# Start-up and final write-out of the block kernel: first weight and input loads, split of the first RMSNorm's squares between engines, and unrolled output loops

A Trainium2 kernel in raw Bass, reviewed for correctness before it was run.

## The reference

~~~python
import jax, jax.numpy as jnp
from jax import lax
import numpy as np
D_MODEL = 2048
BATCH = 1
SEQ = 512
DEPTH = 1
CHUNK = 64
HEAD_DIM = 64
SWA_Q_HEADS = D_MODEL // 128
SWA_KV_HEADS = SWA_Q_HEADS // 4
SWA_WINDOW = 128
SWA_WINDOW_CHUNKS = SWA_WINDOW // CHUNK
SB_HEADS = D_MODEL // 128
SB_BLOCK = 128
N_MEM = 256
X_HEADS = 4
X_HEAD_DIM = 128
FFN_HIDDEN = -(-8 * D_MODEL // 768) * 256
ROPE_THETA = 10000.0
NORM_EPS = 1e-6
NEG_INF = -1e30
SWA_Q_W = SWA_Q_HEADS * HEAD_DIM
SWA_KV_W = SWA_KV_HEADS * HEAD_DIM
SB_W = SB_HEADS * HEAD_DIM
IN_SPLITS = (SWA_Q_W, SWA_Q_W + SWA_KV_W, SWA_Q_W + 2 * SWA_KV_W,
             SWA_Q_W + 2 * SWA_KV_W + SB_W, SWA_Q_W + 2 * SWA_KV_W + 2 * SB_W)
IN_WIDTH = SWA_Q_W + 2 * SWA_KV_W + 3 * SB_W
kernel_name = "hybrid_swa_sink_stickbreaking_gated_block"
def rmsnorm(x, g):
    xf = x.astype(jnp.float32)
    y = xf * lax.rsqrt(jnp.mean(xf * xf, axis=-1, keepdims=True) + NORM_EPS)
    return (y * g.astype(jnp.float32)).astype(x.dtype)
def rope(x, pos):
    half = x.shape[-1] // 2
    inv = ROPE_THETA ** (-jnp.arange(half, dtype=jnp.float32) / half)
    ang = pos.astype(jnp.float32)[..., None] * inv
    cos = jnp.cos(ang)[:, :, None, :]
    sin = jnp.sin(ang)[:, :, None, :]
    x1 = x[..., :half].astype(jnp.float32)
    x2 = x[..., half:].astype(jnp.float32)
    out = jnp.concatenate([x1 * cos - x2 * sin, x2 * cos + x1 * sin], axis=-1)
    return out.astype(x.dtype)
def swa_sink_attention(q, k, v, sinks):
    B, S, HQ, d = q.shape
    HKV = k.shape[2]
    G = HQ // HKV
    NC = S // CHUNK
    qc = q.reshape(B, NC, CHUNK, HKV, G, d)
    kc = k.reshape(B, NC, CHUNK, HKV, d)
    vc = v.reshape(B, NC, CHUNK, HKV, d)
    def band(t):
        parts = [jnp.pad(t, ((0, 0), (w, 0), (0, 0), (0, 0), (0, 0)))[:, :NC]
                 for w in range(SWA_WINDOW_CHUNKS - 1, -1, -1)]
        return jnp.concatenate(parts, axis=2)
    kb, vb = band(kc), band(vc)
    key_chunk = (jnp.arange(NC)[:, None] - (SWA_WINDOW_CHUNKS - 1)
                 + jnp.arange(SWA_WINDOW_CHUNKS * CHUNK)[None, :] // CHUNK)
    valid = key_chunk >= 0
    s = jnp.einsum('bnqkgd,bnskd->bnkgqs', qc, kb).astype(jnp.float32) * (d ** -0.5)
    s = jnp.where(valid[None, :, None, None, None, :], s, NEG_INF)
    sink = sinks.astype(jnp.float32).reshape(HKV, G)[None, None, :, :, None, None]
    m = jnp.maximum(jnp.max(s, axis=-1, keepdims=True), sink)
    p = jnp.exp(s - m)
    p = p / (jnp.sum(p, axis=-1, keepdims=True) + jnp.exp(sink - m))
    o = jnp.einsum('bnkgqs,bnskd->bnqkgd', p.astype(v.dtype), vb)
    return o.reshape(B, S, HQ * d)
def stick_breaking_attention(q, k, v):
    B, S, H, d = q.shape
    NB = S // SB_BLOCK
    qb = q.reshape(B, NB, SB_BLOCK, H, d).transpose(1, 0, 2, 3, 4)
    key_pos = jnp.arange(S)
    def block(args):
        qi, i = args
        q_pos = i * SB_BLOCK + jnp.arange(SB_BLOCK)
        z = jnp.einsum('bthd,bshd->bhts', qi, k).astype(jnp.float32) * (d ** -0.5)
        causal = key_pos[None, :] < q_pos[:, None]
        log_beta = jax.nn.log_sigmoid(z)
        log_1mb = jnp.where(causal, jax.nn.log_sigmoid(-z), 0.0)
        tail = lax.cumsum(log_1mb, axis=3, reverse=True) - log_1mb
        a = jnp.where(causal, jnp.exp(log_beta + tail), 0.0)
        return jnp.einsum('bhts,bshd->bthd', a.astype(v.dtype), v)
    o = lax.map(block, (qb, jnp.arange(NB)))
    return o.transpose(1, 0, 2, 3, 4).reshape(B, S, H * d)
def memory_cross_attention(h, mem_n, w_xq, w_xkv, w_xo):
    B, S, _ = h.shape
    M = mem_n.shape[1]
    q = (h @ w_xq).reshape(B, S, X_HEADS, X_HEAD_DIM)
    kv = (mem_n @ w_xkv).reshape(B, M, 2, X_HEADS, X_HEAD_DIM)
    k, v = kv[:, :, 0], kv[:, :, 1]
    s = jnp.einsum('bqhd,bmhd->bhqm', q, k).astype(jnp.float32) * (X_HEAD_DIM ** -0.5)
    p = jax.nn.softmax(s, axis=-1).astype(v.dtype)
    o = jnp.einsum('bhqm,bmhd->bqhd', p, v).reshape(B, S, X_HEADS * X_HEAD_DIM)
    return o @ w_xo
def swiglu(h, w_gu, w_down):
    g, u = jnp.split(h @ w_gu, 2, axis=-1)
    return (jax.nn.silu(g) * u) @ w_down
def setup_inputs(seed: int = 0) -> dict:
    key = jax.random.key(seed)
    ks = jax.random.split(key, 24)
    f32 = jnp.float32
    def w(k, shape, fan_in):
        return jax.random.normal(k, shape, f32) * (fan_in ** -0.5)
    def gain(k, shape):
        return 1.0 + 0.02 * jax.random.normal(k, shape, f32)
    x = jax.random.normal(ks[0], (BATCH, SEQ, D_MODEL), f32)
    mem = jax.random.normal(ks[1], (BATCH, N_MEM, D_MODEL), f32)
    offset = jax.random.randint(ks[2], (BATCH, 1), 0, 4096, dtype=jnp.int32)
    positions = (jnp.arange(SEQ, dtype=jnp.int32)[None, :] + offset).astype(jnp.int32)
    return {
        "x": x,
        "mem": mem,
        "positions": positions,
        "norm_mix_g": gain(ks[3], (DEPTH, D_MODEL)),
        "w_in": w(ks[4], (DEPTH, D_MODEL, IN_WIDTH), D_MODEL),
        "sinks": 0.5 * jax.random.normal(ks[5], (DEPTH, SWA_Q_HEADS), f32),
        "w_branch_a": w(ks[6], (DEPTH, SWA_Q_W, D_MODEL), SWA_Q_W),
        "w_branch_b": w(ks[7], (DEPTH, SB_W, D_MODEL), SB_W),
        "w_gate": w(ks[8], (DEPTH, D_MODEL, 2 * D_MODEL), D_MODEL),
        "b_gate": 0.02 * jax.random.normal(ks[9], (DEPTH, 2 * D_MODEL), f32),
        "w_out": w(ks[10], (DEPTH, D_MODEL, D_MODEL), D_MODEL),
        "norm_cross_g": gain(ks[11], (DEPTH, D_MODEL)),
        "norm_mem_g": gain(ks[12], (DEPTH, D_MODEL)),
        "w_xq": w(ks[13], (DEPTH, D_MODEL, X_HEADS * X_HEAD_DIM), D_MODEL),
        "w_xkv": w(ks[14], (DEPTH, D_MODEL, 2 * X_HEADS * X_HEAD_DIM), D_MODEL),
        "w_xo": w(ks[15], (DEPTH, X_HEADS * X_HEAD_DIM, D_MODEL), X_HEADS * X_HEAD_DIM),
        "norm_ffn_g": gain(ks[16], (DEPTH, D_MODEL)),
        "w_gu": w(ks[17], (DEPTH, D_MODEL, 2 * FFN_HIDDEN), D_MODEL),
        "w_down": w(ks[18], (DEPTH, FFN_HIDDEN, D_MODEL), FFN_HIDDEN),
        "final_norm_g": gain(ks[19], (D_MODEL,)),
    }
def reference(x, mem, positions, norm_mix_g, w_in, sinks, w_branch_a, w_branch_b,
              w_gate, b_gate, w_out, norm_cross_g, norm_mem_g, w_xq, w_xkv, w_xo,
              norm_ffn_g, w_gu, w_down, final_norm_g):
    B, S, D = x.shape
    for l in range(DEPTH):
        h = rmsnorm(x, norm_mix_g[l])
        proj = h @ w_in[l]
        q_a, k_a, v_a, q_b, k_b, v_b = jnp.split(proj, IN_SPLITS, axis=-1)
        q_a = rope(q_a.reshape(B, S, SWA_Q_HEADS, HEAD_DIM), positions)
        k_a = rope(k_a.reshape(B, S, SWA_KV_HEADS, HEAD_DIM), positions)
        v_a = v_a.reshape(B, S, SWA_KV_HEADS, HEAD_DIM)
        o_a = swa_sink_attention(q_a, k_a, v_a, sinks[l])
        o_b = stick_breaking_attention(q_b.reshape(B, S, SB_HEADS, HEAD_DIM),
                                       k_b.reshape(B, S, SB_HEADS, HEAD_DIM),
                                       v_b.reshape(B, S, SB_HEADS, HEAD_DIM))
        y_a = o_a @ w_branch_a[l]
        y_b = o_b @ w_branch_b[l]
        gates = jax.nn.sigmoid(h @ w_gate[l] + b_gate[l]).reshape(B, S, 2, D)
        x = x + (gates[:, :, 0] * y_a + gates[:, :, 1] * y_b) @ w_out[l]
        hc = rmsnorm(x, norm_cross_g[l])
        mem_n = rmsnorm(mem, norm_mem_g[l])
        x = x + memory_cross_attention(hc, mem_n, w_xq[l], w_xkv[l], w_xo[l])
        hf = rmsnorm(x, norm_ffn_g[l])
        x = x + swiglu(hf, w_gu[l], w_down[l])
    return rmsnorm(x, final_norm_g)
_drawn_inputs = setup_inputs
def setup_inputs(seed=0):
    import zlib
    import numpy as np
    out = dict(_drawn_inputs(seed))
    spreads = {}
    factors = {'norm_mix_g': 6.066,
     'sinks': 8.0,
     'b_gate': 8.0,
     'norm_cross_g': 8.0,
     'norm_mem_g': 8.0,
     'norm_ffn_g': 4.146,
     'final_norm_g': 2.915}
    for name, (base, spread) in spreads.items():
        noise = np.random.default_rng([zlib.crc32(name.encode()), seed]).standard_normal(out[name].shape)
        drawn = base * np.exp(spread * noise) if base else spread * noise
        out[name] = __import__('jax').numpy.asarray(drawn.astype(out[name].dtype))
    for name, factor in factors.items():
        out[name] = (out[name] * factor).astype(out[name].dtype)
    return out
~~~

## The kernel before

This version passed the check below.

Parts that the change does not touch are left out, as marked.

~~~python
import numpy as np
from contextlib import ExitStack, contextmanager
import concourse.bass as bass
from concourse import mybir
P = 128
D = 2048
S = 512
KT = D // P
HD = 64
HALF = HD // 2
SWA_HEADS, SWA_KV = D // 128, D // 128 // 4
SWA_W, KV_W = SWA_HEADS * HD, SWA_KV * HD
SB_W = (D // 128) * HD
PAIRS = SB_W // P
MIX_KT = SB_W // P
NM = 256
XH, XD = 4, 128
FFN = -(-8 * D // 768) * 256
UK = 8
RING = 4
AHEAD = RING - 1
GROUP = 4
GROUPS = FFN // P // GROUP
X_TILES = 2
CHUNK = 64
EPS = 1e-6
NEG = -1e30
ROPE_THETA = 10000.0
QT = S // P
U_SB = 0
U_DB = U_SB + PAIRS * 6
U_SWA = U_DB + KT * 3
U_DA = U_SWA + 4 * 2 + PAIRS * 2
U_OUT = U_DA + KT * 3
U_X = U_OUT + KT * 2
U_XO = U_X + 3 * XH * 2
U_FFN = U_XO + KT // 2
FFN_UNITS = GROUP * 4 + KT // 2
UNITS = U_FFN + GROUPS * FFN_UNITS
A_DB = PAIRS * 4
A_SWA = A_DB + KT * 2
A_DA = A_SWA + 4 + PAIRS
A_OUT = A_DA + KT * 2
A_X = A_OUT + KT * 2
A_XO = A_X + 3 * XH + 2
A_FFN = A_XO + KT
A_END = A_FFN + GROUPS * (GROUP * 2 + KT)
G_MIX, G_CROSS, G_MEM, G_FFN, G_FINAL = (KT * n for n in range(5))
B_GATE = 5 * KT
SINK = B_GATE + 2 * KT
PARAMS = SINK + SWA_HEADS
SB_OFF = (0, 512, 1024, 896)
SB_LEN = tuple(S - P * j for j in range(QT))
SB_COLS = sum(SB_LEN)
ROUND = float(3 << 22)
TWO_PI = (6.28125, 0.0019350051879882812, float(2 * np.pi - 6.28125 - 0.0019350051879882812))
PI_DOWN = 3.1415925
MERGED_EARLY = 6
POOL_TILES = (1, 3, 5, 7, 9, 11)
OTHER_TILES = tuple(m for m in range(KT) if m not in POOL_TILES)
class Tally:
    def __init__(self, n=0):
        self.n, self.loops = n, []
    def at(self, k=0):
        v = self.n + k
        for i, stride in self.loops:
            v = i * stride + v
        return v
    def add(self, k=1):
        self.n += k
@contextmanager
def repeat(eng, times, strides):
    with eng.Fori(0, times) as i:
        began = [(t, t.n, s) for t, s in strides]
        for t, s in strides:
            t.loops.append((i, s))
        yield i
        for t, n, s in began:
            assert t.n - n == s, (t.n - n, s)
            t.n = n + s * times
            t.loops.pop()
def block_kernel(nc, w, xT, memT, params, rope_const, pos, out):
    F32, F32R, BF16, I32 = mybir.dt.float32, mybir.dt.float32r, mybir.dt.bfloat16, mybir.dt.int32
    ALU, ACT, AX = mybir.AluOpType, mybir.ActivationFunctionType, mybir.AxisListType
    ctx = ExitStack()
    with ctx:
        def sb(name, shape, dt, stack=ctx):
            return stack.enter_context(nc.sbuf_tensor(name, shape, dt))
        def sem(name):
            return ctx.enter_context(nc.semaphore(name))
        stat_x = sb("stat_x", [P, 3, 4], F32)
        par = sb("par", [P, PARAMS], F32)
        rc = sb("rc", [P, 2], F32)
        ident = sb("ident", [P, P], F32)
# ... lines 95 to 97 left out
        eps_t = sb("eps_t", [P, 1], F32)
        rstd = sb("rstd", [P, S], F32)
        sq_sum = sb("sq_sum", [P, S], F32)
        act_hi = sb("act_hi", [P, KT, S], F32R)
        act_lo = sb("act_lo", [P, KT, S], F32R)
        raw = sb("raw", [P, RING, UK * P], F32)
        w_hi = sb("w_hi", [P, RING, UK * P], F32R)
        w_lo = sb("w_lo", [P, RING, UK * P], F32R)
        with ExitStack() as a:
            x = sb("x", [P, KT, S], F32, a)
        o_hi = sb("o_hi", [P, MIX_KT, S], F32R)
        o_lo = sb("o_lo", [P, MIX_KT, S], F32R)
        with ExitStack() as a:
            sb_mask = sb("sb_mask", [P, SB_COLS], BF16, a)
            zb = [sb(f"zb{n}", [P, SB_COLS], F32, a) for n in range(2)]
# ... lines 113 to 118 left out
        vt = rb = sq_sum
        with ExitStack() as a:
            merged = sb("merged", [P, KT, S], F32, a)
        act2_hi = sb("act2_hi", [P, UK, S], F32R)
        act2_lo = sb("act2_lo", [P, UK, S], F32R)
        with ExitStack() as a:
            cos_t = sb("cos_t", [P, S], F32, a)
            sin_t = sb("sin_t", [P, S], F32, a)
# ... lines 127 to 135 left out
        qx = sb("qx", [P, XH, S], F32)
        with ExitStack() as a:
            mem = sb("mem", [P, KT, NM], F32, a)
        with ExitStack() as a:
            kx = sb("kx", [P, XH, NM], F32, a)
            vx = sb("vx", [P, 2, XH * XD], F32, a)
            s_x = sb("s_x", [P, 4, NM], F32, a)
            pt_x = sb("pt_x", [P, 2, S], F32, a)
        with ExitStack() as a:
            gt = sb("gt", [P, S], F32, a)
            sg = sb("sg", [P, S], F32, a)
        va_t = tuple(s_a[:, 2 * n:2 * n + 2, :].rearrange("p a b -> p (a b)") for n in range(2))
        gate_b, gate_a = (scaled, vt), (ra, rb)
        sq_half = scaled
        square_tmp = (gt, sg)
        acc = [ctx.enter_context(nc.psum_tensor(f"acc{n}", [P, S], F32)) for n in range(2)]
        ps = [ctx.enter_context(nc.psum_tensor(f"ps{n}", [P, 3 * S], F32)) for n in range(2)]
        raw_in = [sem(f"raw_in{n}") for n in range(RING)]
        hi_done, lo_done = sem("hi_done"), sem("lo_done")
        unit_done = sem("unit_done")
        half_done = sem("half_done")
        acc_free = sem("acc_free")
        par_in, pos_in, mem_in = sem("par_in"), sem("pos_in"), sem("mem_in")
        x_in = [sem(f"x_in{n}") for n in range(KT // X_TILES)]
        const_ready, const_r_ready = sem("const_ready"), sem("const_r_ready")
        half_squared, half_summed = sem("half_squared"), sem("half_summed")
        h_hi, h_lo = sem("h_hi"), sem("h_lo")
        mg_hi, mg_lo = sem("mg_hi"), sem("mg_lo")
# ... lines 164 to 181 left out
        s_done, max_ready, exp_ready, prob_ready = (sem(n) for n in ("s_done", "max_ready", "exp_ready", "prob_ready"))
        ptr_done, pt_ready = sem("ptr_done"), sem("pt_ready")
        hid_hi = sem("hid_hi")
        hid_lo = sem("hid_lo")
        gain_ready, out_ready, stored = sem("gain_ready"), sem("out_ready"), sem("stored")
        act_step, dve_step = sem("act_step"), sem("dve_step")
        def act_tile(k):
            return act_hi[:, k, :], act_lo[:, k, :]
        def hc_tile(k):
            return act_tile(k) if k < UK else (act2_hi[:, k - UK, :], act2_lo[:, k - UK, :])
        def o_tile(k):
            return o_hi[:, k, :], o_lo[:, k, :]
        def act2_tile(k):
            return act2_hi[:, k, :], act2_lo[:, k, :]
        mem_hi_v = act_hi[:, UK:KT, :].rearrange("p a (b n) -> p (a b) n", n=NM)
        mem_lo_v = act_lo[:, UK:KT, :].rearrange("p a (b n) -> p (a b) n", n=NM)
        def mem_tile(k):
            return mem_hi_v[:, k, :], mem_lo_v[:, k, :]
        def f(ap):
            return ap.bitcast(F32)
        block = ctx.enter_context(nc.Block())
        @block.sync
        def _(sp):
            for s in range(RING):
                if s:
                    sp.wait_ge(x_in[2 * s - 1], 16)
                sp.dma_start(raw[:, s, :], w[s, :, :]).then_inc(raw_in[s], 16)
            with sp.Fori(1, UNITS // RING) as i:
                for s in range(RING):
                    sp.wait_ge(lo_done, i * RING + (s - RING + 1))
                    sp.dma_start(raw[:, s, :], w[i * RING + s, :, :]).then_inc(raw_in[s], 16)
            with sp.Fori(0, KT) as m:
                sp.wait_ge(out_ready, m + 1)
                sp.dma_start(out[m, :, :], x[:, m, :]).then_inc(stored, 16)
            sp.wait_ge(stored, 16 * KT)
        @block.gpsimd
        def _(pool):
            step = Tally()
            def link(ins):
                ins.then_inc(sq_ready, 1)
                step.add()
                pool.wait_ge(sq_ready, step.at())
            link(nc.gpsimd.memset(ident[:], 0.0))
            link(nc.gpsimd.affine_select(out=ident[:], in_=ident[:], compare_op=ALU.not_equal, fill=1.0,
                                         base=0, pattern=[[-1, P]], channel_multiplier=1))
            nc.gpsimd.memset(ones[:], 1.0).then_inc(const_ready, 1)
            nc.gpsimd.memset(eps_t[:], EPS).then_inc(const_ready, 1)
            link(nc.gpsimd.memset(zb[0][:, 0:P], 1.0))
            nc.gpsimd.affine_select(out=zb[0][:, 0:P], in_=zb[0][:, 0:P], compare_op=ALU.is_gt, fill=0.0,
                                    base=0, pattern=[[-1, P]], channel_multiplier=1).then_inc(const_ready, 1)
            link(nc.gpsimd.memset(sb_mask[:], 0.0))
            for j in range(QT):
                d = sb_mask[:, SB_OFF[j]:SB_OFF[j] + P]
                last = nc.gpsimd.affine_select(out=d, in_=d, compare_op=ALU.is_gt, fill=NEG, base=0,
                                               pattern=[[1, P]], channel_multiplier=-1)
# ... lines 237 to 240 left out
            link(nc.gpsimd.memset(sq_sum[:], 0.0))
            for m in POOL_TILES:
                pool.wait_ge(x_in[m // X_TILES], 16)
                squares(x[:, m, :], rstd[:], sq_sum[:])
            nc.gpsimd.tensor_copy(sq_sum[:, 0:1], sq_sum[:, 0:1]).then_inc(sq_done, 1)
            pool.wait_ge(acc_free, A_SWA)
# ... lines 247 to 251 left out
            pool.wait_ge(mem_in, 16)
            link(nc.gpsimd.memset(mem_stat[:], 0.0))
            with repeat(pool, KT, [(step, 2)]) as m:
                squares(mem[:, m, :], rstd[:, 0:NM], mem_stat[:])
            nc.gpsimd.tensor_copy(mem_stat[:, 0:1], mem_stat[:, 0:1]).then_inc(sq_done, 1)
            def x_squares(first_out):
                pool.wait_ge(acc_free, first_out + 1)
                link(nc.gpsimd.memset(sq_sum[:], 0.0))
                with repeat(pool, KT, [(step, 2)]) as m:
                    pool.wait_ge(acc_free, m + (first_out + 1))
                    squares(x[:, m, :], rstd[:], sq_sum[:])
                nc.gpsimd.tensor_copy(sq_sum[:, 0:1], sq_sum[:, 0:1]).then_inc(sq_done, 1)
            x_squares(A_OUT + KT)
            pool.wait_ge(acc_free, A_XO + 1)
            link(nc.gpsimd.memset(sq_sum[:], 0.0))
            for m in range(KT):
                pool.wait_ge(cross_squared, m + 1)
                ins = nc.gpsimd.tensor_tensor(sq_sum[:], sq_sum[:], square_tmp[m % 2][:], ALU.add)
                ins.then_inc(cross_summed, 1)
                pool.wait_ge(cross_summed, m + 1)
        @block.scalar
        def _(act):
            act.dma_start(par[:], params).then_inc(par_in, 16)
            def load_x():
                for c in range(KT // X_TILES):
                    part = slice(X_TILES * c, X_TILES * (c + 1))
                    act.dma_start(x[:, part, :], xT[:, part, :]).then_inc(x_in[c], 16)
            load_x()
            hd, step, pair, out_no, tr = Tally(), Tally(), Tally(), Tally(), Tally()
            def link(ins):
                ins.then_inc(act_step, 1)
                step.add()
                act.wait_ge(act_step, step.at())
            converted = Tally()
            def convert():
                s = converted.n % RING
                loop = [(i, st // RING) for i, st in converted.loops]
                turn = converted.n // RING + 1
                for i, st in loop:
                    turn = i * st + turn
                act.wait_ge(raw_in[s], turn * 16)
                if converted.loops or converted.n >= RING:
                    act.wait_ge(unit_done, converted.at(1 - RING))
                nc.scalar.activation(w_hi[:, s, :], raw[:, s, :], ACT.Copy).then_inc(hi_done, 1)
                converted.add()
            def units(n=1):
                for _ in range(n):
                    convert()
            def x_square(m):
                if m in OTHER_TILES:
                    n = OTHER_TILES.index(m)
                    if n >= 2:
                        act.wait_ge(half_summed, n)
                    nc.scalar.activation(pf[n % 2][:, 0:S], x[:, m, :], ACT.Square).then_inc(half_squared, 1)
            convert()
            act.wait_ge(par_in, 16)
            for m in range(KT):
                if m % X_TILES == 0:
                    act.wait_ge(x_in[m // X_TILES], 16)
                nc.scalar.activation(act_hi[:, m, :], x[:, m, :], ACT.Copy,
                                     scale=par[:, G_MIX + m:G_MIX + m + 1]).then_inc(h_hi, 1)
                if m < 12:
                    x_square(m)
                if m in (3, 7):
                    convert()
            for m in range(12, KT):
                x_square(m)
            assert converted.n == AHEAD
            def std(n, bank, dst, width):
                act.wait_ge(stat_done, n)
                if n == 1:
                    act.wait_ge(const_ready, 4)
                nc.scalar.activation(dst[:, 0:width], bank[:, 0:width], ACT.Sqrt, bias=eps_t[:, 0:1],
                                     scale=1.0 / D).then_inc(std_ready, 1)
            def soft(par_):
                act.wait_ge(zb_ready, hd.at(1 + par_))
                link(nc.scalar.activation(pf[par_][:], zb[par_][:], ACT.Abs))
                link(nc.scalar.activation(pf[par_][:], pf[par_][:], ACT.Exp, scale=-1.0))
                nc.scalar.activation(pf[par_][:], pf[par_][:], ACT.Ln, bias=1.0).then_inc(soft_ready, 1)
            def p_high(par_):
                act.wait_ge(p_ready, hd.at(1 + par_))
                nc.scalar.activation(pa_hi[par_][:], pf[par_][:], ACT.Copy).then_inc(p_hi_done, 1)
            def a_high(par_):
                act.wait_ge(u_ready, hd.at(1 + par_))
                nc.scalar.activation(pf[par_][:], zb[par_][:], ACT.Exp).then_inc(a_ready, 1)
                act.wait_ge(a_ready, hd.at(1 + par_))
                nc.scalar.activation(pa_hi[par_][:], pf[par_][:], ACT.Copy).then_inc(a_hi_done, 1)
            def o_high(par_):
                act.wait_ge(pv_done, hd.at(1 + par_))
                rows = slice(HD * par_, HD * par_ + HD)
                nc.scalar.activation(o_hi[rows, pair.at(), :], ps[par_][rows, 0:S], ACT.Copy)\
                    .then_inc(o_hi_done, 1)
# ... lines 344 to 373 left out
            units(2)
            std(1, ps[0], rstd, S)
            units(1)
            qk_high(q_hi)
# ... lines 378 to 380 left out
            out_no.add()
            nc.scalar.preload_act_table_set("natural_log_exp_and_others")
            with repeat(act, (PAIRS - 2) // 2, [(converted, 12), (hd, 4), (step, 8), (pair, 2), (out_no, 8), (tr, 2)]):
                sb_body()
                sb_body()
            sb_body()
            def sigmoid(tile, column):
                read_out()
                nc.scalar.activation(tile[:], tile[:], ACT.Sigmoid, bias=par[:, bass.ds(column, 1)])\
                    .then_inc(sig_ready, 1)
            def gates(tiles_, first, merge=lambda first, n: None):
                def turn(m):
                    units(2)
                    out_no.add(2)
                    for b in range(2):
                        units(2)
                        sigmoid(tiles_[b], m + (b + 2 + first))
                nc.scalar.preload_act_table_set("sigmoid_and_others")
                with repeat(act, (KT // 2 - 1) // 2, [(converted, 12), (out_no, 8)]) as i:
                    turn(i * 4)
                    turn(i * 4 + 2)
# ... lines 402 to 454 left out
            def swa_o(t, hf):
                act.wait_ge(pv_done, 2 * PAIRS + 2 * t + hf + 1)
                for h in range(2):
                    rows = slice(HD * h, HD * h + HD)
                    last = nc.scalar.activation(o_hi[rows, t, 2 * P * hf:2 * P * (hf + 1)],
                                                ps[hf][rows, 2 * S + 2 * P * h:2 * S + 2 * P * (h + 1)], ACT.Copy)
# ... lines 461 to 470 left out
                if t:
                    swa_o(t - 1, 1)
                units()
                swa_exp(t, 1)
                if t < PAIRS - 1:
                    rotate_q(t + 1)
                swa_pt(t, 0)
                units()
                swa_o(t, 0)
                swa_pt(t, 1)
            units()
            swa_o(PAIRS - 1, 1)
            out_no.n = A_DA
            for b in range(2):
                sigmoid(gate_a[b], B_GATE + b)
            swa.n, hd.n = 2 * PAIRS, 4 * PAIRS
            def merged_high(first, n):
                act.wait_ge(unit_done, U_OUT - 2)
                for m in range(first, first + n):
                    act.wait_ge(mix_ready, m + 1)
                    nc.scalar.activation(act_hi[:, m, :], merged[:, m, :], ACT.Copy).then_inc(mg_hi, 1)
            gates(gate_a, B_GATE, merged_high)
            act.wait_ge(unit_done, U_OUT)
            load_x()
            act.dma_start(mem[:], memT).then_inc(mem_in, 16)
            with repeat(act, KT // 4, [(converted, 4)]):
                units(4)
            out_no.add(KT)
            def x_high(dst, m, gain):
                read_out()
                nc.scalar.activation(dst, x[:, m, :], ACT.Copy, scale=par[:, bass.ds(m + gain, 1)])\
                    .then_inc(h_hi, 1)
            for half, dst in ((0, act_hi), (1, act2_hi)):
                with repeat(act, 2, [(converted, 4), (out_no, 4)]) as i:
                    for b in range(4):
                        units()
                        x_high(dst[:, i * 4 + b, :], i * 4 + (b + UK * half), G_CROSS)
            act.wait_ge(unit_done, U_X)
            act.wait_ge(mem_in, 16)
            def mem_high(first, n):
                for m in range(first, first + n):
                    nc.scalar.activation(mem_hi_v[:, m, :], mem[:, m, :], ACT.Copy,
                                         scale=par[:, G_MEM + m:G_MEM + m + 1]).then_inc(mem_hi, 1)
            mem_high(0, KT // 2)
            units()
            mem_high(KT // 2, KT // 2)
            units()
            std(2, ps[0], rstd, S)
            units(2)
            std(3, ps[1], mem_stat, NM)
# ... lines 521 to 562 left out
            def hidden(t, first=False):
                if first:
                    units()
                    std(4, ps[0], rstd, S)
                    units()
                    nc.scalar.preload_act_table_set("sigmoid_and_others")
                else:
                    units(2)
# ... lines 571 to 581 left out
            def ffn(first=0, last=False):
                with repeat(act, GROUP - first, [(converted, 4), (out_no, 2)]) as t:
                    hidden(t + first)
                if last:
# ... lines 586 to 599 left out
            assert converted.n == UNITS
            std(5, ps[1], rstd, S)
        @block.vector
        def _(dve):
# ... lines 604 to 607 left out
                step.add()
                dve.wait_ge(dve_step, step.at())
            def units(n=1):
                for _ in range(n):
                    s = converted.n % RING
                    dve.wait_ge(hi_done, converted.at(1))
                    nc.vector.tensor_tensor(w_lo[:, s, :], raw[:, s, :], f(w_hi[:, s, :]), ALU.subtract)\
                        .then_inc(lo_done, 1)
                    converted.add()
            def output():
                a = acc[out_no.n % 2]
                out_no.add()
                return a
            unit = Tally()
            def rstd_of(n, dst, width):
                dve.wait_ge(std_ready, n)
                nc.vector.reciprocal(dst[:, 0:width], dst[:, 0:width]).then_inc(rstd_ready, 1)
                dve.wait_ge(rstd_ready, n)
            def scale_out(dst, k=2):
                unit.add(k)
                dve.wait_ge(unit_done, unit.at())
                nc.vector.tensor_tensor(dst, output()[:], rstd[:], ALU.mult).then_inc(acc_free, 1)
            nc.vector.memset(stat_x[:, 2, :], 0.0).then_inc(hid_lo, 1)
            for n in range(2):
                nc.vector.memset(stat_x[:, n, :], 0.0).then_inc(ps_free, 1)
            dve.wait_ge(const_ready, 4)
            nc.vector.tensor_copy(ones_r[:], ones[:]).then_inc(const_r_ready, 1)
            nc.vector.tensor_copy(tri_r[:], zb[0][:, 0:P]).then_inc(const_r_ready, 1)
            units(1)
            h = Tally()
            def x_low(dst, hi, m, gain):
                dve.wait_ge(h_hi, h.at(1))
                nc.vector.scalar_tensor_tensor(dst, x[:, m, :], par[:, bass.ds(m + gain, 1)], f(hi),
                                               ALU.mult, ALU.subtract).then_inc(h_lo, 1)
                h.add()
            nc.vector.memset(sq_half[:], 0.0).then_inc(half_summed, 1)
            def add_square(m):
                if m in OTHER_TILES:
                    n = OTHER_TILES.index(m)
                    dve.wait_ge(half_squared, n + 1)
                    dve.wait_ge(half_summed, n + 1)
                    nc.vector.tensor_tensor(sq_half[:], sq_half[:], pf[n % 2][:, 0:S], ALU.add)\
                        .then_inc(half_summed, 1)
            for m in range(KT):
                x_low(act_lo[:, m, :], act_hi[:, m, :], m, G_MIX)
                if m < 12:
                    add_square(m)
                if m in (3, 7):
                    units()
            for m in range(12, KT):
                add_square(m)
            def z_out(n):
                dve.wait_ge(z_done, hd.at(1 + n))
                nc.vector.scalar_tensor_tensor(zb[n][:], ps[n][:, 0:SB_COLS], HD ** -0.5, sb_mask[:],
                                               ALU.mult, ALU.add).then_inc(zb_ready, 1)
            def softplus(n):
                dve.wait_ge(soft_ready, hd.at(1 + n))
                nc.vector.scalar_tensor_tensor(pf[n][:], zb[n][:], 0.0, pf[n][:], ALU.max, ALU.add)\
                    .then_inc(p_ready, 1)
            def log_beta(n):
                dve.wait_ge(p_ready, hd.at(1 + n))
                nc.vector.tensor_tensor(zb[n][:], zb[n][:], pf[n][:], ALU.subtract).then_inc(lb_ready, 1)
            def p_low(n):
                dve.wait_ge(p_hi_done, hd.at(1 + n))
                nc.vector.tensor_tensor(pa_lo[n][:], pf[n][:], f(pa_hi[n][:]), ALU.subtract)\
                    .then_inc(p_lo_done, 1)
            def tail(n):
                dve.wait_ge(t_done, hd.at(1 + n))
                nc.vector.tensor_tensor(zb[n][:], zb[n][:], ps[n][:, 0:SB_COLS], ALU.subtract)\
                    .then_inc(u_ready, 1)
            def a_low(n):
                dve.wait_ge(a_hi_done, hd.at(1 + n))
                nc.vector.tensor_tensor(pa_lo[n][:], pf[n][:], f(pa_hi[n][:]), ALU.subtract)\
                    .then_inc(a_lo_done, 1)
            def o_low(n):
                dve.wait_ge(o_hi_done, hd.at(1 + n))
                rows = slice(HD * n, HD * n + HD)
                nc.vector.tensor_tensor(o_lo[rows, pair.at(), :], ps[n][rows, 0:S], f(o_hi[rows, pair.at(), :]),
                                        ALU.subtract).then_inc(ps_free, 1)
# ... lines 687 to 742 left out
            units(2)
            rstd_of(1, rstd, S)
            units(1)
            qk_out(q_hi, q_lo)
# ... lines 747 to 757 left out
            def gates(tiles_, first_pass):
# ... lines 759 to 781 left out
                moves = [(converted, 12), (unit, 12), (out_no, 8), (sig, 4)]
                with repeat(dve, (KT // 2 - 1) // 2, moves + ([] if first_pass else [(mixed, 4)])) as i:
                    for n in range(2):
                        branches(i * 4 + 2 * n)
# ... lines 786 to 826 left out
            def swa_max(t, hf):
# ... lines 828 to 835 left out
                for n in range(2):
                    sink = SINK + 2 * t + n
                    last = nc.vector.tensor_scalar(st[:, 0, 2 * n:2 * n + 2], st[:, 0, 2 * n:2 * n + 2],
                                                   par[:, sink:sink + 1], None, ALU.max)
                link(last)
                link(nc.vector.tensor_scalar(st[:, 1, :], st[:, 0, :], -1.0, None, ALU.mult))
                for n in range(2):
                    sink = SINK + 2 * t + n
                    last = nc.vector.tensor_scalar(st[:, 2, 2 * n:2 * n + 2], st[:, 1, 2 * n:2 * n + 2],
                                                   par[:, sink:sink + 1], None, ALU.add)
                last.then_inc(max_ready, 1)
            def swa_prob(t, hf):
# ... lines 848 to 856 left out
            def swa_o(t, hf):
                dve.wait_ge(o_hi_done, 2 * PAIRS + 2 * t + hf + 1)
                for n in range(2):
                    rows = slice(HD * n, HD * n + HD)
                    cols = slice(2 * P * hf, 2 * P * (hf + 1))
                    last = nc.vector.tensor_tensor(o_lo[rows, t, cols],
                                                   ps[hf][rows, 2 * S + 2 * P * n:2 * S + 2 * P * (n + 1)],
# ... lines 864 to 868 left out
            dve.wait_ge(trig_ready, 1)
            link(nc.vector.scalar_tensor_tensor(sin_t[:], sin_t[:], rc[:, 1:2], rstd[:], ALU.mult, ALU.mult))
            link(nc.vector.tensor_tensor(cos_t[:], cos_t[:], rstd[:], ALU.mult))
            units(2)
            rope(ka[:, 0, :], 0)
# ... lines 874 to 906 left out
            for m in range(KT):
                if m % X_TILES == 0:
                    dve.wait_ge(x_in[m // X_TILES], 32)
                units()
                unit.add()
                dve.wait_ge(unit_done, unit.at())
                add_out(m)
            for half, hi, lo in ((0, act_hi, act_lo), (1, act2_hi, act2_lo)):
                with repeat(dve, 2, [(converted, 4), (unit, 4), (out_no, 4), (h, 4)]) as i:
                    for b in range(4):
                        units()
# ... lines 918 to 921 left out
            def mem_low(first, n):
                for m in range(first, first + n):
                    dve.wait_ge(mem_hi, m + 1)
                    nc.vector.scalar_tensor_tensor(mem_lo_v[:, m, :], mem[:, m, :], par[:, G_MEM + m:G_MEM + m + 1],
                                                   f(mem_hi_v[:, m, :]), ALU.mult, ALU.subtract).then_inc(mem_lo, 1)
            mem_low(0, KT // 2)
            units()
            mem_low(KT // 2, KT // 2)
            units()
            rstd_of(2, rstd, S)
            scale_out(qx[:, 0, :])
            units(2)
# ... lines 934 to 1000 left out
            def hidden(t, first=False):
                if first:
                    units()
                    rstd_of(4, rstd, S)
                    units()
                else:
# ... lines 1007 to 1010 left out
                link(nc.vector.tensor_tensor(gt[:], gt[:], sg[:], ALU.mult))
                link(nc.vector.tensor_tensor(gt[:], gt[:], rstd[:], ALU.mult))
                sig.add()
                units(2)
# ... lines 1015 to 1028 left out
            def ffn(first=0, last=False):
                with repeat(dve, GROUP - first, [(converted, 4), (unit, 4), (out_no, 2), (sig, 1), (step, 2),
                                                 (hid, 1)]) as t:
                    hidden(t + first)
                def down(m, split):
# ... lines 1034 to 1037 left out
                    if last:
                        add_final_square(m - 1)
                    dve.wait_ge(unit_done, unit.at(1))
                    add_out(m + 1)
                    if last:
                        add_final_square(m)
                    unit.add()
                    half.add()
                if last:
                    for n in range(KT // 2):
                        down(2 * n, n < KT // 2 - AHEAD)
                else:
                    with repeat(dve, 2, [(converted, 4), (unit, 4), (out_no, 8), (half, 4)]) as i:
                        for b in range(4):
                            down(i * 8 + 2 * b, True)
            hidden(0, True)
            ffn(first=1)
            with repeat(dve, GROUPS - 2, [(converted, FFN_UNITS), (unit, FFN_UNITS), (out_no, GROUP * 2 + KT),
                                          (sig, GROUP), (step, 2 * GROUP), (hid, GROUP), (half, KT // 2)]):
                ffn()
            ffn(last=True)
            assert out_no.n == A_END and unit.n == UNITS and converted.n == UNITS
            rstd_of(5, rstd, S)
            with dve.Fori(0, KT) as m:
                nc.vector.scalar_tensor_tensor(x[:, m, :], x[:, m, :], par[:, bass.ds(m + G_FINAL, 1)], rstd[:],
                                               ALU.mult, ALU.mult).then_inc(out_ready, 1)
        @block.tensor
        def _(pe):
            u, out_no, hd, tr, swa = Tally(), Tally(), Tally(), Tally(), Tally()
            half, hid = Tally(), Tally()
            def output():
                a = acc[out_no.n % 2]
                if out_no.loops or out_no.n >= 2:
                    pe.wait_ge(acc_free, out_no.at(-1))
                out_no.add()
                return a
            def split_products(dst, pairs):
                for n, (wh, wl, ah, al) in enumerate(pairs):
                    nc.tensor.matmul(dst, wh, ah, start=n == 0, stop=False)
                    nc.tensor.matmul(dst, wh, al, start=False, stop=False)
                    last = nc.tensor.matmul(dst, wl, ah, start=False, stop=n == len(pairs) - 1)
                return last
            def unit(dst, tiles, start, stop, arrive=None):
                s = u.n % RING
                pe.wait_ge(lo_done, u.at(1))
                for k, (ah, al) in enumerate(tiles):
                    if arrive:
                        pe.wait_ge(*arrive(k))
# ... lines 1086 to 1091 left out
            def two_outputs(ready=None, value=None):
                s = u.n % RING
                pe.wait_ge(lo_done, u.at(1))
                order = [(n, k) for n in range(2) for k in range(GROUP)]
# ... lines 1096 to 1122 left out
            def scores(n):
                if n == 0:
                    pe.wait_ge(qk_lo_done, hd.at(2))
                pe.wait_ge(ps_free, hd.at(n + 1))
                rows = slice(HD * n, HD * n + HD)
                for j in range(QT):
                    keys, cols = slice(P * j, P * (j + 1)), slice(P * j, S)
                    last = split_products(ps[n][:, SB_OFF[j]:SB_OFF[j] + SB_LEN[j]],
                                          [(k_hi[rows, keys], k_lo[rows, keys], q_hi[rows, cols], q_lo[rows, cols])])
                last.then_inc(z_done, 1)
            def tails(n):
                pe.wait_ge(p_lo_done, hd.at(1 + n))
                for j in range(QT):
                    terms = [(tri_r, j)] + [(ones_r, i) for i in range(j + 1, QT)]
                    for m, (mat, i) in enumerate(terms):
                        dst = ps[n][:, SB_OFF[j] + P * (i - j):SB_OFF[j] + SB_LEN[j]]
                        cols = slice(SB_OFF[i], SB_OFF[i] + SB_LEN[i])
                        nc.tensor.matmul(dst, mat[:], pa_hi[n][:, cols], start=m == 0, stop=False)
                        last = nc.tensor.matmul(dst, mat[:], pa_lo[n][:, cols], start=False, stop=m == len(terms) - 1)
                last.then_inc(t_done, 1)
            def values(n):
# ... lines 1144 to 1146 left out
                for j in range(QT):
                    toks, cols = slice(P * j, P * (j + 1)), slice(SB_OFF[j], SB_OFF[j] + SB_LEN[j])
                    dst = ps[n][:, P * j:S]
                    nc.tensor.matmul(dst, v_hi[:, toks], pa_hi[n][:, cols], start=j == 0, stop=False)
# ... lines 1151 to 1197 left out
            pe.wait_ge(sq_done, 1)
            pe.wait_ge(half_summed, len(OTHER_TILES) + 1)
            nc.tensor.matmul(ps[0][:, 0:S], ones[:], sq_sum[:], start=True, stop=False)
            nc.tensor.matmul(ps[0][:, 0:S], ones[:], sq_half[:], start=False, stop=True).then_inc(stat_done, 1)
            unit(dst, second, False, True)
            panel(act_tile)
# ... lines 1204 to 1225 left out
            def swa_scores(t, hf):
                if hf == 0:
                    pe.wait_ge(qa_ready, t + 3)
                for i in range(2):
                    qt = 2 * hf + i
                    for n in range(2):
                        rows = slice(HD * n, HD * n + HD)
                        for side, kb in ((0, max(qt - 1, 0)), (1, qt)):
                            at = S * n + 2 * P * i + P * side
# ... lines 1235 to 1395 left out
GQ = SWA_HEADS // SWA_KV
LOWER = [g * GQ + i for g in range(0, SWA_KV, 2) for i in range(GQ)]
HEADS = [h + o * GQ for h in LOWER for o in (0, 1)]
# ... lines 1399 to 1421 left out
def kernel(x, mem, positions, norm_mix_g, w_in, sinks, w_branch_a, w_branch_b, w_gate, b_gate, w_out,
           norm_cross_g, norm_mem_g, w_xq, w_xkv, w_xo, norm_ffn_g, w_gu, w_down, final_norm_g):
    import concourse.bacc as bacc
    from concourse.bass_utils import run_bass_kernel_spmd
    a = {k: np.asarray(v) for k, v in locals().items() if k not in ("bacc", "run_bass_kernel_spmd")}
# ... lines 1427 to 1434 left out
    arrays = {
# ... lines 1436 to 1439 left out
        "rope_const": np.stack([np.tile(inv, P // HALF), np.tile(sign, P // HD)], axis=1),
# ... lines 1441 to 1444 left out
    args = [nc.dram_tensor(k, v.shape, mybir.dt.from_np(v.dtype), kind="ExternalInput").ap() for k, v in arrays.items()]
    out = nc.dram_tensor("out_t", (KT, P, S), mybir.dt.float32, kind="ExternalOutput").ap()
# ... lines 1447 to 1450 left out
~~~

## The change

The change shortens the head and tail of the kernel. The second and third weight slots are loaded from the scalar queue between chunks of `x`, so each arrives when it is first converted. The scalar and vector engines now produce every high/low activation tile before they turn to squares. GpSimd takes one more tile of the sum of squares, and the square-root table set is loaded early. At the end, the final scaling and the output stores are unrolled so that they use constant indices.

~~~diff
--- before.py
+++ after.py
@@ -55,9 +55,9 @@
 ROUND = float(3 << 22)
 TWO_PI = (6.28125, 0.0019350051879882812, float(2 * np.pi - 6.28125 - 0.0019350051879882812))
 PI_DOWN = 3.1415925
 MERGED_EARLY = 6
-POOL_TILES = (1, 3, 5, 7, 9, 11)
+POOL_TILES = (1, 3, 5, 7, 9, 11, 13)
 OTHER_TILES = tuple(m for m in range(KT) if m not in POOL_TILES)
 class Tally:
     def __init__(self, n=0):
         self.n, self.loops = n, []
@@ -201,17 +201,16 @@
             return ap.bitcast(F32)
         block = ctx.enter_context(nc.Block())
         @block.sync
         def _(sp):
-            for s in range(RING):
-                if s:
-                    sp.wait_ge(x_in[2 * s - 1], 16)
-                sp.dma_start(raw[:, s, :], w[s, :, :]).then_inc(raw_in[s], 16)
+            sp.dma_start(raw[:, 0, :], w[0, :, :]).then_inc(raw_in[0], 16)
+            sp.wait_ge(x_in[KT // X_TILES - 1], 16)
+            sp.dma_start(raw[:, 3, :], w[3, :, :]).then_inc(raw_in[3], 16)
             with sp.Fori(1, UNITS // RING) as i:
                 for s in range(RING):
                     sp.wait_ge(lo_done, i * RING + (s - RING + 1))
                     sp.dma_start(raw[:, s, :], w[i * RING + s, :, :]).then_inc(raw_in[s], 16)
-            with sp.Fori(0, KT) as m:
+            for m in range(KT):
                 sp.wait_ge(out_ready, m + 1)
                 sp.dma_start(out[m, :, :], x[:, m, :]).then_inc(stored, 16)
             sp.wait_ge(stored, 16 * KT)
         @block.gpsimd
@@ -271,13 +270,16 @@
                 pool.wait_ge(cross_summed, m + 1)
         @block.scalar
         def _(act):
             act.dma_start(par[:], params).then_inc(par_in, 16)
-            def load_x():
-                for c in range(KT // X_TILES):
-                    part = slice(X_TILES * c, X_TILES * (c + 1))
-                    act.dma_start(x[:, part, :], xT[:, part, :]).then_inc(x_in[c], 16)
-            load_x()
+            def load_x(c):
+                part = slice(X_TILES * c, X_TILES * (c + 1))
+                act.dma_start(x[:, part, :], xT[:, part, :]).then_inc(x_in[c], 16)
+            for c in range(KT // X_TILES):
+                load_x(c)
+                if c in (2, 5):
+                    s = (c + 1) // 3
+                    act.dma_start(raw[:, s, :], w[s, :, :]).then_inc(raw_in[s], 16)
             hd, step, pair, out_no, tr = Tally(), Tally(), Tally(), Tally(), Tally()
             def link(ins):
                 ins.then_inc(act_step, 1)
                 step.add()
@@ -302,20 +304,19 @@
                     n = OTHER_TILES.index(m)
                     if n >= 2:
                         act.wait_ge(half_summed, n)
                     nc.scalar.activation(pf[n % 2][:, 0:S], x[:, m, :], ACT.Square).then_inc(half_squared, 1)
+            nc.scalar.preload_act_table_set("sqrt_and_others")
             convert()
             act.wait_ge(par_in, 16)
             for m in range(KT):
                 if m % X_TILES == 0:
                     act.wait_ge(x_in[m // X_TILES], 16)
                 nc.scalar.activation(act_hi[:, m, :], x[:, m, :], ACT.Copy,
                                      scale=par[:, G_MIX + m:G_MIX + m + 1]).then_inc(h_hi, 1)
-                if m < 12:
-                    x_square(m)
-                if m in (3, 7):
+                if m in (5, 11):
                     convert()
-            for m in range(12, KT):
+            for m in range(KT):
                 x_square(m)
             assert converted.n == AHEAD
             def std(n, bank, dst, width):
                 act.wait_ge(stat_done, n)
@@ -490,9 +491,10 @@
                     act.wait_ge(mix_ready, m + 1)
                     nc.scalar.activation(act_hi[:, m, :], merged[:, m, :], ACT.Copy).then_inc(mg_hi, 1)
             gates(gate_a, B_GATE, merged_high)
             act.wait_ge(unit_done, U_OUT)
-            load_x()
+            for c in range(KT // X_TILES):
+                load_x(c)
             act.dma_start(mem[:], memT).then_inc(mem_in, 16)
             with repeat(act, KT // 4, [(converted, 4)]):
                 units(4)
             out_no.add(KT)
@@ -627,8 +629,9 @@
                 unit.add(k)
                 dve.wait_ge(unit_done, unit.at())
                 nc.vector.tensor_tensor(dst, output()[:], rstd[:], ALU.mult).then_inc(acc_free, 1)
             nc.vector.memset(stat_x[:, 2, :], 0.0).then_inc(hid_lo, 1)
+            nc.vector.memset(sq_half[:], 0.0).then_inc(half_summed, 1)
             for n in range(2):
                 nc.vector.memset(stat_x[:, n, :], 0.0).then_inc(ps_free, 1)
             dve.wait_ge(const_ready, 4)
             nc.vector.tensor_copy(ones_r[:], ones[:]).then_inc(const_r_ready, 1)
@@ -639,9 +642,8 @@
                 dve.wait_ge(h_hi, h.at(1))
                 nc.vector.scalar_tensor_tensor(dst, x[:, m, :], par[:, bass.ds(m + gain, 1)], f(hi),
                                                ALU.mult, ALU.subtract).then_inc(h_lo, 1)
                 h.add()
-            nc.vector.memset(sq_half[:], 0.0).then_inc(half_summed, 1)
             def add_square(m):
                 if m in OTHER_TILES:
                     n = OTHER_TILES.index(m)
                     dve.wait_ge(half_squared, n + 1)
@@ -649,13 +651,11 @@
                     nc.vector.tensor_tensor(sq_half[:], sq_half[:], pf[n % 2][:, 0:S], ALU.add)\
                         .then_inc(half_summed, 1)
             for m in range(KT):
                 x_low(act_lo[:, m, :], act_hi[:, m, :], m, G_MIX)
-                if m < 12:
-                    add_square(m)
-                if m in (3, 7):
+                if m in (5, 11):
                     units()
-            for m in range(12, KT):
+            for m in range(KT):
                 add_square(m)
             def z_out(n):
                 dve.wait_ge(z_done, hd.at(1 + n))
                 nc.vector.scalar_tensor_tensor(zb[n][:], ps[n][:, 0:SB_COLS], HD ** -0.5, sb_mask[:],
@@ -1057,10 +1057,10 @@
                 ffn()
             ffn(last=True)
             assert out_no.n == A_END and unit.n == UNITS and converted.n == UNITS
             rstd_of(5, rstd, S)
-            with dve.Fori(0, KT) as m:
-                nc.vector.scalar_tensor_tensor(x[:, m, :], x[:, m, :], par[:, bass.ds(m + G_FINAL, 1)], rstd[:],
+            for m in range(KT):
+                nc.vector.scalar_tensor_tensor(x[:, m, :], x[:, m, :], par[:, G_FINAL + m:G_FINAL + m + 1], rstd[:],
                                                ALU.mult, ALU.mult).then_inc(out_ready, 1)
         @block.tensor
         def _(pe):
             u, out_no, hd, tr, swa = Tally(), Tally(), Tally(), Tally(), Tally()
~~~

## The check

The check is the build for the chip, then a run in the instruction-level simulator with its race detector on. The run must end, and the outputs must be finite and agree with the reference within bounds. The ways it can end:

A. it passes
B. a data race: two accesses to the same memory (SBUF, PSUM or DRAM) that nothing orders, a PSUM bank conflict among them
C. a semaphore race: a wait that different increments can meet, or an increment or clear that is not ordered with a wait and can change what the wait sees
D. deadlock or hang: instructions wait on each other for ever, whether the build finds the cycle, the simulator stops, or the run times out
E. NaN or inf turns up in an output or on the way
F. wrong values: finite, but they differ from the reference by more than the check allows
G. a read of memory that was never written or still holds another tile's data, or an access out of bounds
H. the build refuses the kernel: no space, an operand or instruction that the hardware rules do not allow, or a check of the builder such as low-precision accumulation
I. the chip stops the program with an error

## The review, before the run

**Weight ring `raw`.** All four slots still get one first load. SP loads 0 and 3. ACT loads `s = (c + 1) // 3`, which is 1 at c=2 and 2 at c=5. `convert()` waits `raw_in[s]` for `turn * 16`, which is 16 on the first turn.

Slots 1 and 2 are now written by two queues, so their reload needs an order. SP waits `lo_done >= i * RING + (s - RING + 1)`, which for i=1, s=1 is 2. That value needs the DVE subtract of unit 1. The subtract waited `hi_done >= 2`, and that convert waited `raw_in[1] >= 16`. The ACT load has therefore landed in full before SP starts the second one, and 32 cannot be reached early. Slot 2 follows the same chain with 3.

**SP's new wait on `x_in[7]`.** The ACT sequencer issues all x loads before any wait, so SP cannot be held for ever. The second increment of `x_in[7]` comes after `unit_done >= U_OUT`. That needs unit 3, whose load SP issues after this wait, so wait and increment are ordered.

**Early unit counts.** ACT converts once before the loop and at m=5 and 11. DVE calls `units` once before its loop and at the same two values of m. Both give three, and `assert converted.n == AHEAD` holds. None of these needs `unit_done`. The following `units(2)` is unchanged and needs at most `unit_done >= 1`.

**Squares.** `OTHER_TILES` is now 0, 2, 4, 6, 8, 10, 12, 14, 15, nine tiles.
- `half_summed` gets one from the memset and nine from the adds, ten in all. PE waits `len(OTHER_TILES) + 1`, also ten.
- Square n≥2 overwrites `pf[n % 2]` after `half_summed >= n`, which means adds 0 to n-2 are done. Add n-2 is the last reader of that buffer.
- Add n waits `half_squared >= n + 1` and `half_summed >= n + 1`. The scheme also holds when all squares run after the tile loop.
- DVE finishes its `x_low` calls without needing a square, so there is no cycle with ACT.

**GpSimd tile 13.** It waits `x_in[6] >= 16`, and chunk 6 holds tiles 12 and 13. `link` counts through `step`, so the extra increments move later targets by the same amount. `x` shares its space with `o_hi`/`o_lo`. GpSimd's reads end at `sq_done`, PE waits for that before the statistic, and ACT writes `o_hi` only after `stat_done`.

**Place of least trust: the earlier `memset(sq_half[:])`.** It moved ahead of `dve.wait_ge(const_ready, 4)`. It would race if `scaled` overlapped what GpSimd is building, namely `zb[0][:, 0:P]` or `sb_mask`. The allocation of `scaled` is not shown.

However, `gate_b` uses `scaled` while `merged` is live. `merged` starts where `sb_mask` starts and spans 16·512·4 = 32768 bytes. `sb_mask` takes 2560 bytes and `zb[0]` the next 5120, so both lie inside `merged`, and `scaled` must lie outside. `pf` is live together with `sq_half` already in the passing version. The first add still waits `half_summed >= 1`.

**Table preload.** The Trainium skill's page "ScalarE: Activation LUTs" lists `sqrt_and_others` as a set and says cheap functions such as copy are in every set. The build loads a table wherever a function lacks one. The call form is already used elsewhere in the kernel.

**Tail.** `G_FINAL + m` names the same column as `bass.ds(m + G_FINAL, 1)`. There are sixteen `out_ready` increments, waits 1 to 16, and `stored` ends at 256 = `16 * KT`. Each store follows its own tile's multiply.

**Second x load.** The visible call is rewritten to pass `c`, and later waits for 32 still match.

**Numerics and space.** The grouping of an fp32 sum changes, and tile 13 is now squared by GpSimd instead of ACT. No tensor is added.

Chances: A 93%, B 2%, C 1%, D 1%, E 0.5%, F 0.5%, G 0.5%, H 1%, I 0.5%.

Forecast: A

## The result

The version passed the check.

## Which parts matter

Each of these was run through the same check:

- the change without its part at lines 205 to 213 (from `for s in range(RING):`) of the kernel before: failed with a data race ("RaceCondition: Single-core race (core 0) / WRITE(raw) without proper synchronization with prior op WRITE(raw) that updates raw_in1 to 16, but this WRITE only waited on raw_in1 >= 0. Both are SDMA packets (numbered per (queue, engine) ring, over the whole run, in the order their producers registered them): prior is packets on HWDGE queue of Activation (qActDynamicHW) engines 0,1,2,3,4,5,6,7,8,9,10,11,12,13,14,15 (#4 on engine 0); current is packets on HWDGE queue of SP (qSPDynamicHW) engines 0,1,2,3,4,5,6,7,8,9,10,11,12,13,14,15 (#1 on engine 0): differen")
- the change without its part at lines 631 to 643 (from `for n in range(2):`) of the kernel before: passed the check

## Why

**Two queues writing `raw`.** Four first loads fill four slots: SP writes 0 and 3, and ACT writes 1 (after `x` chunk 2) and 2 (after chunk 5). Within the first turn no slot has two writers.

The run without the part at lines 205 to 213 shows what that is worth. It kept SP's old loop over all four slots beside ACT's new loads of 1 and 2, and failed with "WRITE(raw) without proper synchronization with prior op WRITE(raw) that updates raw_in1 to 16, but this WRITE only waited on raw_in1 >= 0". The packet numbers fit. On Activation, #4 comes after `par` and `x` chunks 0 to 2. On SP, #1 is the second load. That part also holds the unrolling of SP's output loop, which no run separates from it. The race named is on `raw`.

**Reloads of slots 1 and 2.** These now cross from ACT's queue to SP's. SP waits `sp.wait_ge(lo_done, i * RING + (s - RING + 1))`. At i=1 that is 2 for slot 1 and 3 for slot 2.
- `lo_done` reaches 2 only when DVE has subtracted unit 1, after `dve.wait_ge(hi_done, converted.at(1))`.
- That convert ran after `act.wait_ge(raw_in[s], turn * 16)`, so ACT's load had landed in full.

SP's wait on `x_in[KT // X_TILES - 1]` does not order a reload after ACT's convert and DVE's subtract, which read the slot. It was put in ahead of slot 3's first load and counts another transfer. Reloading slot 1 on that wait alone would rest on no semaphore of ACT's slot 1 transfer (not run), and the Trainium skill's "DMA: Bandwidth & Descriptors" says completion is not first-in, first-out per issuing engine.

**No hang at the start.** ACT issues `par`, all eight chunks and both weight loads before its first wait. SP's wait for chunk 7 therefore does not depend on SP's own later loads.

**Squares after the tile loop.** ACT's tile loop waits for `x_in` and the first-turn `raw_in`, and for nothing from DVE. DVE's loop waits for `h_hi` and `hi_done` from ACT. Only after its loop does ACT wait on DVE, through `act.wait_ge(half_summed, n)`.

By then every `h_hi` that DVE's loop needs is already issued. `half_summed >= n` means the memset and adds 0 to n-2 are done, so `pf[n % 2]` is free for square n. Waiting for n-1 would let square n overwrite what add n-2 still reads (not run).

**Counts.** `POOL_TILES` has seven entries and `OTHER_TILES` nine. One memset and nine adds raise `half_summed` to 10, and PE waits for `len(OTHER_TILES) + 1`, also 10. A literal 11, right for the ten tiles before, would never be met (not run). Both engines take units before their loop and at m=5 and m=11, which makes three.

**The moved memset.** `sq_half` is cleared before `dve.wait_ge(const_ready, 4)` instead of just before `add_square`. The change without that part, lines 631 to 643, also passed, so the earlier place is not needed for correctness. In both places the first add waits for `half_summed >= 1`.

**Tail.** Sixteen multiplies raise `out_ready` in tile order, sixteen stores wait for 1 to 16, and the last wait is `16 * KT`. Unrolling changes how indices are formed, not their values.

**Not settled.** No run separates the seventh GpSimd tile, the later squares, the table preload or the unrolled tail; they rest on the pass of the whole and on the code. The allocation of `scaled` is among the lines left out.

## On a chip

The pass does not show that splitting the first loads over two queues shortens the start on a chip: the Trainium skill's "DMA: Bandwidth & Descriptors" says SP and ACT transfers run on the same 16 DMA engines and interleave. The order on `raw` does not depend on that timing, because by the code each reload waits on `lo_done`.

## The review in hindsight

The forecast of A was right. The deciding step was the `raw` paragraph: "That value needs the DVE subtract of unit 1", followed back through `hi_done >= 2` to `raw_in[1] >= 16`. That chain is what orders the reload of a slot whose first writer sits on another queue. The review also noted "All four slots still get one first load", and the run without the new SP lines shows that losing this gives a data race on `raw`.

It placed the least trust in the earlier `memset(sq_half[:])`. The concern was reasonable, because `scaled` is allocated in lines left out, and the argument through `merged` is an inference. The runs show both positions passing. The riskier place was the split of `raw` between two queues, where undoing the SP half alone raced. The review had worked that place out in full, so the ranking cost nothing.

## What to carry to other kernels

When a buffer's first load moves to another DMA queue, remove the old load in the same change; keeping both left two unordered writes to one slot and failed as a data race. Then follow each later write on the old queue back through its semaphores to the full completion count of the load on the new queue. A wait on some other transfer of that queue that uses fewer of the DMA engines does not replace this, because completion is not first-in, first-out per issuing engine.
